# A change to a kernel

A Trainium2 kernel in raw Bass. Each change is traced through the code before it is run; then its result is given, and at the end why.

## The inputs

From the reference program:

~~~python
D_MODEL = 1024
BATCH = 1
SEQ = 256
DEPTH = 2
N_MEM = 256
D_MIX = D_MODEL
CONV_HEADS = 4
CONV_DIM = D_MIX // 4
CONV_WIDTH = 3
REC_HEADS = 4
REC_DIM = D_MIX // 2
REC_HEAD_DIM = REC_DIM // REC_HEADS
REC_EXPAND = 128
REC_FDIM = REC_HEADS * REC_EXPAND
CHUNK = 64
POOL_DIM = D_MIX - CONV_DIM - REC_DIM
POOL_WINDOWS = (2, 4, 8, 16)
POOL_GROUP = POOL_DIM // len(POOL_WINDOWS)
D_IN = 3 * CONV_DIM + 2 * REC_FDIM + 2 * REC_DIM + POOL_DIM
CA_HEADS = 4
CA_HEAD_DIM = D_MODEL // CA_HEADS
D_FF = 2816
ALPHA = (2.0 * DEPTH) ** 0.25
BETA = (8.0 * DEPTH) ** -0.25
LN_EPS = 1e-5
RMS_EPS = 1e-6
DEPTH_2 = 1
PLE_DIM = 256
LRU_WIDTH = D_MODEL
LRU_BLOCKS = 8
LRU_BLOCK = LRU_WIDTH // LRU_BLOCKS
CONV_WIDTH_2 = 4
LRU_C = 8.0
LRU_A_MIN = 0.9
LRU_A_MAX = 0.999
GLA_HEADS = 4
GLA_DK = D_MODEL // 2 // GLA_HEADS
GLA_DV = D_MODEL // GLA_HEADS
GLA_RANK = 16
GLA_TAU = 16.0
GLA_CHUNK = 64
N_EXPERTS = 32
TOP_K = 4
D_FF_2 = D_MODEL
SWIGLU_LIMIT = 7.0
SWIGLU_ALPHA = 1.702
def setup_inputs(seed=0):
    out = dict(first_inputs(seed))
    for name, value in second_inputs(seed + 1).items():
        if name != "x":
            out[name + "_2"] = value
    return out
def setup_inputs(seed=0):
    import zlib
    import numpy as np
    out = dict(_drawn_inputs(seed))
    spreads = {}
    factors = {'rec_norm_g': 4.74,
     'pool_scale': 3.691,
     'ln2_g_2': 8.66,
     'ln2_b_2': 8.146,
     'w_ple_gate_2': 23.656,
     'b_ple_gate_2': 200.0,
     'p_2': 5.97,
     'w_ple_2': 5.932}
    for name, (base, spread) in spreads.items():
        noise = np.random.default_rng([zlib.crc32(name.encode()), seed]).standard_normal(out[name].shape)
        drawn = base * np.exp(spread * noise) if base else spread * noise
        out[name] = __import__('jax').numpy.asarray(drawn.astype(out[name].dtype))
    for name, factor in factors.items():
        out[name] = (out[name] * factor).astype(out[name].dtype)
    return out
~~~

## The kernel

This version passes the check below. Parts that the changes do not touch are left out, as marked.

~~~python
from contextlib import ExitStack, contextmanager
import numpy as np
import concourse.bass as bass
from concourse import mybir
F32 = mybir.dt.float32
F32R = mybir.dt.float32r
U8 = mybir.dt.uint8
ALU = mybir.AluOpType
ACT = mybir.ActivationFunctionType
AX = mybir.AxisListType
P = 128
T = 256
TT = T // P
D = 1024
DT = D // P
# ... lines 16 to 19 left out
RING = 12
SLOT = 2048
ALPHA = (2.0 * LAYERS) ** 0.25
ALPHA2 = 2.0 ** 0.25
LN_EPS = 1e-5
HEADS = 4
# ... lines 26 to 29 left out
CAP = 64
# ... lines 31 to 36 left out
COLS_EVEN_ODD = {"ln1_g_2": 0, "ln1_b_2": 4}
Q, K, PR, SU, FQ, FK, AA, AX_, V, Y = 0, 1024, 2048, 3072, 4096, 5120, 6144, 7168, 7680, 9728
MEMT, KT, VM, CC, UP = 11776, 13824, 15872, 17920, 18432
PU, SA, SB, PM, TC = 8704, 18948, 19492, 20036, 20548
XC, XA, R, IG, TH = 11776, 13824, 13824, 15904, 17952
WORK = 20804
HDH, HDL, MEMH = Q, PR, MEMT
WH, XH, XL, ML = 6, 9, 10, 11
# ... lines 45 to 51 stand in the diff
PTOK, PTURN, PLE = AA, AA + 512, TH
FIRST_PAIR = WH
class Book:
    def __init__(self):
# ... lines 56 to 63 left out
    def __init__(self, book, sem, key, unit=1):
        self.book, self.sem, self.key, self.unit = book, sem, key, unit
        self.n, self.loops = 0, []
    def add(self, name):
        self.n += 1
        assert (self.key, name) not in self.book.place, (self.key, name)
        self.book.place[self.key, name] = (self.n, tuple(self.loops))
        return self.sem
    def at(self, name, plus=0, **iters):
        if self.book.old_place is None:
            return 1
        n, loops = self.book.old_place[self.key, name]
        v = plus + n
        for loop in loops:
            per = self.book.old_per[self.key, loop]
            it = iters[loop] if loop in iters else self.book.iters[loop]
            if per and not (isinstance(it, int) and it == 0):
                v = v + it * per
        return v * self.unit
@contextmanager
def counted(book, eng, name, n, lines, also=None):
    start = [ln.n for ln in lines]
    for ln in lines:
        ln.loops.append(name)
# ... lines 88 to 93 left out
    for ln, s in zip(lines, start):
        ln.loops.pop()
        ln.book.per[ln.key, name] = ln.n - s
        ln.n = s + (ln.n - s) * n
class Fork:
# ... lines 99 to 102 left out
    def end(self, branch, offset):
        for i, ln in enumerate(self.lines):
            self.book.place[ln.key, (self.name, branch)] = (ln.n, ())
            if self.book.old_place is not None:
                ends = [self.book.old_place[ln.key, (self.name, b)][0] for b in ("few", "many")]
                if max(ends) > ln.n:
                    if ln.n > self.start[i]:
                        self.eng.wait_ge(ln.sem, ln.n + offset[i])
                    self.eng.sem_inc(ln.sem, max(ends) - ln.n)
            self.most[i] = max(self.most[i], ln.n)
            ln.n = self.start[i]
    def level(self, branch, ln):
        mark = (self.name, "level")
        self.book.place[ln.key, mark + (branch,)] = (ln.n, ())
        if self.book.old_place is not None:
            most = max(self.book.old_place[ln.key, mark + (b,)][0] for b in ("few", "many"))
            if most > ln.n:
                self.eng.wait_ge(ln.sem, ln.n)
                self.eng.sem_inc(ln.sem, most - ln.n)
                ln.n = most
    def join(self, name=None):
        for ln, n in zip(self.lines, self.most):
# ... lines 125 to 144 left out
def program(nc, book, a):
    book.iters = {}
    with ExitStack() as ctx:
# ... lines 148 to 151 left out
        with nc.sbuf_tensor("ring", [P, RING, SLOT], F32) as ring, nc.sbuf_tensor("work", [P, WORK], F32) as work:
            pass
        ring_halves = [sb(f"ring_halves{i}", [P, SLOT], F32R) for i in range(RING)]
        work_halves, at = {}, 0
# ... lines 156 to 162 left out
        hn = sb("hn", [P, TT, D])
        hT = sb("hT", [P, DT, T])
        ident = sb("ident", [P, P])
# ... lines 166 to 175 left out
        small = sb("small", [P, 64])
# ... lines 177 to 183 left out
        ps = ctx.enter_context(nc.psum_tensor("ps", [P, 8, 512], F32))
        loaded = [line(f"loaded{s}", 16) for s in range(RING + len(EXTRA))]
        used = [line(f"used{s}") for s in range(RING + len(EXTRA))]
        emptied = [line(f"emptied{b}") for b in range(8)]
        pe_full = line("pe_full")
        act_done = line("act_done")
        dve_done = line("dve_done")
# ... lines 191 to 196 left out
        lnp_in = line("lnp_in", 16)
# ... lines 198 to 200 left out
        bias_in = line("bias_in", 16)
# ... lines 202 to 206 left out
        def w(off, size, shape=None, **kw):
            v = work[:, off:off + size]
            return v.rearrange(shape, **kw) if shape else v
# ... lines 210 to 215 left out
        attn = w(AA, 1024, "p (t h s) -> p t h s", t=TT, h=HEADS)
# ... lines 217 to 271 left out
        def _(sp):
            xin = a["x"].rearrange("a (t p) n -> p (a t) n", p=P)
            sp.dma_start(ident[:], a["c_ident"]).then_inc(x_in[0].add("ident"), 16)
            for t in range(TT):
                sp.dma_start(h[:, t, :], xin[:, t, :]).then_inc(x_in[t].add("x"), 16)
            pos, size = [0], [WH]
            def load(name, src, shape, part=P, **kw):
# ... lines 279 to 286 left out
                dst = ring[0:part, s, 0:n]
                if shape:
                    dst = dst.rearrange(shape, **kw)
                sp.wait_ge(used[s].sem, used[s].at(name))
                sp.dma_start(dst, src).then_inc(loaded[s].sem, 16)
            def load_pair(name, second, src):
                n = pos[0] % len(CELLS)
                pos[0] += 2
                s, s2 = CELLS[n], CELLS[n + 1]
                loaded[s].add(name)
                for x, i in ((name, s), (second, s2)):
                    used[i].add(x)
                    slot_of[x] = i
                    sp.wait_ge(used[i].sem, used[i].at(x))
                    plain(sp)
                if s < RING:
                    sp.dma_start(ring[:, s:s + 2, :].rearrange("p s n -> p (s n)"), src).then_inc(loaded[s].sem, 16)
                    return
# ... lines 305 to 317 stand in the diff
            def rows(wt, k0, n=2):
                return wt.rearrange("(k p) n -> p k n", p=P)[:, k0:k0 + n, :]
            def ln_params(tag, g, b, i=0):
                at = LNP[tag[0]]
                sp.wait_ge(h_ready.sem, h_ready.at(("h", before_ln(tag))))
                for half, x in enumerate((g, b)):
                    sp.dma_start(w(at + half * D, D), x[i:i + 1, :].to_broadcast([P, D]))\
                        .then_inc(lnp_in.add((tag, half)), 16)
            def params():
                sp.dma_start(cnt[:], a["c_cnt"]).then_inc(prm.add("cnt"), 16)
                sp.dma_start(brout[:], a["b_router_2"]).then_inc(prm.add("brout"), 16)
                def row(name, b, at):
# ... lines 330 to 332 left out
                    sp.dma_start(work[at:at + v.shape[0], Y + b * P:Y + b * P + P], v)\
# ... lines 334 to 339 left out
                for nm, at in COLS_EVEN_ODD.items():
                    sp.dma_start(work[at:at + 4, Y + 384:Y + 640], a[nm].rearrange("a (k n) -> (a k) n", n=CH))\
# ... lines 342 to 344 left out
                sp.wait_ge(dve_done.sem, dve_done.at("zeros"))
                pool_w = a["pool_w"].rearrange("l g c d -> c (l g) d")
                for L in range(LAYERS):
                    for g in range(4):
                        lo = 64 * (g % 2)
                        sp.dma_start(wpool[lo:lo + 64, L, g // 2, lo:lo + 64], pool_w[:, L * 4 + g, :])\
                            .then_inc(prm.add("all" if (L, g) == (LAYERS - 1, 3) else ("wpool", L, g)), 16)
            lng, lnb = (a[x].rearrange("l j n -> (l j) n") for x in ("ln_g", "ln_b"))
            def ffn(tag, wg, wu, wd):
# ... lines 354 to 365 left out
                if tag[0] == "f2":
                    sp.wait_ge(pe_full.sem, pe_full.at(("sc", 3, L)))
# ... lines 368 to 384 left out
            for L in range(LAYERS):
# ... lines 386 to 408 left out
                sp.wait_ge(pe_full.sem, pe_full.at(("ms", "r", 1, L)))
# ... lines 410 to 441 left out
            sp.wait_ge(dve_done.sem, dve_done.at("scan"))
            ln_params(("A",), a["ln1_g_2"], a["ln1_b_2"])
            sp.dma_start(w(ROUTER, 256, "p (k n) -> p k n", k=4),
                         a["w_router_2"].rearrange("a (k p r) n -> p (a k) (r n)", p=P, r=2))\
                .then_inc(tables.add("router"), 16)
            sp.dma_start(w(BEFORE, 256), a["c_moe"].rearrange("p a n -> p (a n)")).then_inc(tables.add("before"), 16)
            sp.dma_start(w(BUPROWS, 512), a["b_up_2"].rearrange("a e (j n) -> (a e j) n", n=512))\
                .then_inc(tables.add("all"), 16)
            for j in range(4):
                cols2(f"ma{j}", 5136 + CH * j)
            wout2 = a["w_out_2"].rearrange("a k n -> (a k) n")
            for j in range(4):
# ... lines 454 to 459 stand in the diff
            sp.dma_start(w(V, 2048, "p (k n) -> p k n", k=2), rows(a["w_ple_2"].rearrange("a k n -> (a k) n"), 0))\
                .then_inc(ple_in.add("wple"), 16)
            slot_used(sp, "ma3")
            def expert(i, e):
                for k in range(0, DT, 2):
                    load_pair(weight(i, "u", k), weight(i, "u", k + 1), wup[:, e, k // 2, :])
# ... lines 466 to 474 stand in the diff
                    expert(i, e * TURN + i)
            expert(LAST, EXPERTS - 1)
            pos[0], size[0] = 0, RING
# ... lines 478 to 481 left out
            s = pos[0] % RING
            used[s].add("last norm")
            slot_of["last norm"] = s
            sp.wait_ge(used[s].sem, used[s].at("last norm"))
            for i, x in enumerate(("ln2_g_2", "ln2_b_2")):
                sp.dma_start(ring[:, s, i * D:i * D + D], a[x][0:1, :].to_broadcast([P, D]))\
                    .then_inc(loaded[s].add("last norm" if i else "last norm scale"), 16)
            out = a["out"].rearrange("a (t p) n -> p (a t) n", p=P)
            for t in range(TT):
                for half in range(2):
                    c = slice(half * 512, half * 512 + 512)
                    sp.wait_ge(dve_done.sem, dve_done.at(("out", t, half)))
                    sp.dma_start(out[:, t, c], h[:, t, c]).then_inc(out_done.add((t, half)), 16)
            sp.wait_ge(out_done.sem, 64)
        @block.tensor
        def _(pe):
            for s in range(RING + len(EXTRA)):
# ... lines 499 to 501 left out
            def open_bank(b, name):
                emptied[b].add(name)
                pe.wait_ge(emptied[b].sem, emptied[b].at(name))
# ... lines 505 to 512 left out
            def full(mm, name):
                mm.then_inc(pe_full.add(name), 1)
# ... lines 515 to 549 left out
            def transposes(tag, t, src):
# ... lines 551 to 553 left out
                for k in range(DT):
                    if tag != ("x",) and k == 0:
                        pe.wait_ge(dve_done.sem, dve_done.at(("hn half", tag, t)))
# ... lines 557 to 561 left out
            def normed(tag, t):
                pe.wait_ge(dve_done.sem, dve_done.at(("hn", tag, t)))
# ... lines 564 to 684 left out
            def outputs(tag, units, vals):
                per = units // HEADS
                pe.wait_ge(dve_done.sem, dve_done.at(("attn", tag)))
# ... lines 688 to 929 left out
            def router(t):
# ... lines 931 to 933 left out
                for k in range(DT):
                    mm = pe.matmul(ps[:, 2 * t, 0:32], hT[:, k, t * P:t * P + P], w(ROUTER + k * 32, 32),
                                   start=False, stop=(k == DT - 1))
                full(mm, ("router", t))
            def embedding(t, half):
                b = 4 + 2 * t + half
                open_bank(b, ("ple", t, half))
                for kk in range(2):
                    mm = pe.matmul(ps[:, b, :], w(PTURN + kk * T + t * P, P),
                                   w(V + kk * D + half * 512, 512), start=(kk == 0), stop=(kk == 1))
                full(mm, ("ple", t, half))
# ... lines 945 to 947 left out
            for t in range(TT):
                for kt in range(2):
                    mm = pe.transpose(ps[:, 1, kt * T + t * P:kt * T + t * P + P],
                                      w(PTOK + t * 256 + kt * P, P), ident[:])
            full(mm, "ptok")
# ... lines 953 to 956 left out
            transposes(after, 1, hn)
            embedding(0, 1)
            router(1)
            open_bank(3, "bup")
            for r in range(4):
                mm = pe.transpose(ps[:, 3, r * P:r * P + P], work[:, bass.ds(BUPROWS + r, P, step=4)], ident[:])
            full(mm, "bup")
            embedding(1, 0)
            open_bank(0, "pos")
            pe.wait_ge(dve_done.sem, dve_done.at("chosen"))
            chosen = [work[:, CHOSEN + 32 * t:CHOSEN + 32 * t + 32] for t in range(TT)]
            before = w(BEFORE, P)
            for o, terms in ((64, [(ones[:], chosen[0]), (ones[:], chosen[1])]), (0, [(before, chosen[0])]),
                             (32, [(ones[:], chosen[0]), (before, chosen[1])])):
                for i, (lhs, rhs) in enumerate(terms):
# ... lines 972 to 991 stand in the diff
                    open_bank(b, name)
            def whole_rows(name, lhs, is_first, is_last, here=False):
                s = slot_of[name] if here else arrived(name)
                for kk in range(2):
                    for t in range(TT):
                        for half in range(2):
                            mm = pe.matmul(ps[:, 4 + 2 * t + half, :], lhs(kk, t),
                                           cell(s)[:, kk * D + half * 512:kk * D + half * 512 + 512],
                                           start=(is_first and kk == 0), stop=(is_last and kk == 1))
                mm.then_inc(used[s].sem, 1)
            def gather_rows(name):
# ... lines 1003 to 1007 left out
                full(mm, name)
            def combine(name):
                for t in range(TT):
                    for half in range(2):
                        lo = half * CAP
                        mm = pe.matmul(ps[:, 4 + 2 * t + half, :], work[lo:lo + CAP, GGT + t * P:GGT + t * P + P],
                                       work[lo:lo + CAP, YS:YS + 512], start=False, stop=False,
                                       skip_group_check=True)
                    if name == "end few":
                        full(mm, (name, t))
                if name != "end few":
                    full(mm, name)
            def few():
                def gate_up(ph):
                    for x in range(2):
                        open_bank(x, (ph, "gu", x))
                    for k in range(DT):
                        name = weight(ph, "u", k)
                        s = arrived(name) if k % 2 == 0 else slot_of[name]
                        for x in range(2):
                            for lo, c0 in ((0, 0), (CAP, D)):
                                mm = pe.matmul(ps[lo:lo + CAP, x, :],
# ... lines 1030 to 1032 left out
                            if k == DT - 1 and x == 0:
                                full(mm, (ph, "gu", 0))
                        mm.then_inc(used[s].sem, 1)
                def rows_turned(name, turned_name):
                    evacuated(2, name)
                    open_bank(0, turned_name)
                    for b in range(4):
                        mm = pe.transpose(ps[:, 0, b * P:b * P + P],
                                          rows_of[:, bass.ds(CH * (b // 2) + b % 2, P, step=2)], ident[:])
                    full(mm, turned_name)
                def turned(ph, x):
                    pe.wait_ge(emptied[x].sem, emptied[x].at((ph, "gu", x), 1))
                    emptied[x].add((ph, "gut", x))
                    for f in range(4):
                        mm = pe.transpose(ps[:, x, f * P:f * P + P],
                                          gut[:, bass.ds(512 * x + f, P, step=4)], ident[:])
                    full(mm, (ph, "gut", x))
                def gates_turned(ph):
                    open_bank(2, (ph, "GT"))
                    if ph == LAST:
                        pe.wait_ge(dve_done.sem, dve_done.at("last gates"))
                    for t in range(TT):
                        mm = pe.transpose(ps[:, 2, t * P:t * P + P], work[:, GG + t * P:GG + t * P + P], ident[:])
                    full(mm, (ph, "GT"))
                def down(ph):
                    open_bank(3, (ph, "y"))
                    for j in range(4):
# ... lines 1060 to 1063 left out
                        for kk in range(2):
                            f = 2 * j + kk
                            for half in range(2):
                                mm = pe.matmul(ps[half * CAP:half * CAP + CAP, 3, :],
                                               work[:, ACTS + f * CAP:ACTS + f * CAP + CAP],
# ... lines 1069 to 1074 stand in the diff
                    if ph != LAST:
# ... lines 1076 to 1090 stand in the diff
                        expert(i)
                expert(LAST)
                evacuated(3, (LAST, "y"))
                fork.level("few", pe_full)
                combine("end few")
            def many():
                def gate_up(ph, j):
                    for what, bank, c0 in (("g", 2 * (j % 2), 0), ("u", 2 * (j % 2) + 1, D)):
                        open_bank(bank, (ph, "all", what, j))
                        for pt in range(2):
                            o = c0 + 512 * (j // 2) + 2 * (j % 2) + pt
                            for k in range(DT):
# ... lines 1103 to 1105 left out
                                mm = pe.matmul(ps[:, bank, pt * T:pt * T + T], cell(s)[:, bass.ds(o, P, step=4)],
# ... lines 1107 to 1109 left out
                        if (j, what) != (3, "u"):
                            full(mm, (ph, "all", what, j))
# ... lines 1112 to 1116 left out
                def expert(ph):
                    gate_up(ph, 0)
                    gate_up(ph, 1)
                    open_acc((ph, "moe"))
                    down(ph, 0)
                    gate_up(ph, 2)
                    down(ph, 1)
# ... lines 1124 to 1130 stand in the diff
                        expert(i)
                expert(LAST)
                fork.level("many", pe_full)
                for t in range(TT):
                    for half in range(2):
                        b = 4 + 2 * t + half
                        open_bank(b, "summed")
                        mm = pe.matmul(ps[:, b, :], ident[:], hn[:, t, half * 512:half * 512 + 512],
                                       start=True, stop=True)
                    full(mm, ("end many", t))
            def gate_biases(branch):
                row = arrived("bpg")
                for b in range(4):
                    open_bank(b, ("pg", branch))
                    o = 512 * (b % 2)
                    mm = pe.matmul(ps[:, b, :], ones[0:1, :], ring[0:1, row, o:o + 512], start=True, stop=False)
                mm.then_inc(used[row].sem, 1)
            pe.wait_ge(h_ready.sem, h_ready.at(("h", ("A",))))
# ... lines 1149 to 1154 stand in the diff
            n = pe.value_load(most[0:1, 0:1])
            with pe.If(n < CAP + 1):
                few()
                gate_biases("few")
                fork.end("few", [0] * 9)
            with pe.Else():
                many()
                gate_biases("many")
                fork.end("many", [0] * 9)
            fork.join("experts done")
            last = ("B",)
            def gate_part(t, half, j):
                s = slot_of[f"pg{j}"]
                for kk in range(2):
                    mm = pe.matmul(ps[:, 2 * t + half, :], hT[:, 2 * j + kk, t * P:t * P + P],
                                   ring[:, s, kk * D + half * 512:kk * D + half * 512 + 512],
                                   start=False, stop=(j == 3 and kk == 1))
                return mm
            transposes(last, 0, hn)
# ... lines 1174 to 1178 left out
            transposes(last, 1, hn)
# ... lines 1180 to 1183 left out
            full(mm, ("pg", 0))
            turned_copied(last, 1)
            for half in range(2):
                for j in range(4):
                    mm = gate_part(1, half, j)
                full(mm, ("pg", 1, half))
        @block.scalar
        def _(act):
            def done(ins, name):
                ins.then_inc(act_done.add(name), 1)
            def mine(name):
                act.wait_ge(act_done.sem, act_done.at(name))
            def copy_out(bank, dst, src=None):
                nc.scalar.copy(dst, ps[:, bank, :] if src is None else src).then_inc(emptied[bank].sem, 1)
            def pe_group(name):
                act.wait_ge(pe_full.sem, pe_full.at(name))
            def bank_empty(b, name):
                act.wait_ge(emptied[b].sem, emptied[b].at(name, 1))
            def high(name):
                s = slot_of[name]
                act.wait_ge(loaded[s].sem, loaded[s].at(name))
                nc.scalar.copy(high_of(name)[:], ring[:, s, :]).then_inc(hi_done.add(name), 1)
# ... lines 1206 to 1232 left out
            def ln(tag, gname, i, between=None):
                parts = tail_of(tag)
                for t in range(TT):
                    if t == 1 and between:
                        between()
                    act.wait_ge(dve_done.sem, dve_done.at(("var", tag, t)))
                    done(nc.scalar.activation(rstd[:, t:t + 1], mv[:, t, 1:2], ACT.Sqrt, bias=epsc[:, 0:1]),
                         ("std", tag, t))
                    evac_T(tag, t, gname, i)
                    if tag[0] != "A":
                        x_high(tag, t)
                        for name in (parts[:2] if t == 0 else parts[2:]):
                            next_high(name)
            def ffn(tag):
# ... lines 1247 to 1268 left out
                for c in range(1, 11):
# ... lines 1270 to 1275 left out
                    if opening and c == 5:
# ... lines 1277 to 1279 left out
                        nc.scalar.copy(flat[:, 256:288], ps[:, 0, 256:288]).then_inc(emptied[0].sem, 1)
# ... lines 1281 to 1433 left out
            nc.scalar.copy(work[0:16, FQ:FQ + T], ps[0:16, 0, 0:T]).then_inc(emptied[0].sem, 1)
# ... lines 1435 to 1534 left out
            ln(("A",), ("ln1_g_2", "ln1_b_2"), 0, turned_p)
            for t in range(TT):
                act.wait_ge(dve_done.sem, dve_done.at(("rmax", t)))
                done(nc.scalar.activation(work[:, GATES + t * 32:GATES + t * 32 + 32],
                                          work[:, LOGIT + t * 32:LOGIT + t * 32 + 32], ACT.Exp,
                                          bias=small[:, 40 + t:41 + t]), ("rexp", t))
            pe_group("bup")
            nc.scalar.copy(w(BUP, 512, "p (i r) -> p r i", r=4), ps[:, 3, :].rearrange("p (r i) -> p r i", r=4))\
                .then_inc(emptied[3].sem, 1)
            def embedded(t, half):
                pe_group(("ple", t, half))
                copy_out(4 + 2 * t + half, w(PLE + t * D + half * 512, 512))
# ... lines 1547 to 1554 stand in the diff
                    pe_group(name)
                    copy_out(0, w(XG, 512, "p (x b c) -> p b x c", x=2, b=4),
                             ps[:, 0, :].rearrange("p (b x c) -> p b x c", b=4, x=2))
                def expert(ph):
                    pe_group((ph, "gu", 0))
# ... lines 1560 to 1562 left out
                    if ph != LAST:
                        pe_group((ph, "xg"))
# ... lines 1565 to 1570 left out
                        columns_back((ph, "xgt"))
                    pe_group((ph, "GT"))
                    nc.scalar.copy(w(GGT, 256), ps[:, 2, 0:256]).then_inc(emptied[2].sem, 1)
                    slot_used(act, weight(ph, "d", 3))
# ... lines 1575 to 1580 stand in the diff
                    for i in range(1, LAST):
                        expert(i)
                expert(LAST)
            def many():
                def expert(ph):
                    for j in range(4):
                        act.wait_ge(emptied[2 * (j % 2)].sem, emptied[2 * (j % 2)].at((ph, "all", "g", j), 1))
# ... lines 1588 to 1593 stand in the diff
                        expert(i)
                expert(LAST)
            act.wait_ge(dve_done.sem, dve_done.at("most"))
            fork = Fork(book, act, "experts", [act_done])
            n = act.value_load(most[0:1, 0:1])
            with act.If(n < CAP + 1):
                few()
                fork.end("few", [0])
            with act.Else():
                many()
                fork.end("many", [0])
# ... lines 1605 to 1613 left out
            nc.scalar.activation(small[:, 62:63], epsc[:, 0:1], ACT.Sigmoid)
# ... lines 1615 to 1617 left out
            pe_group(("pg", 0))
            gate(0, 0)
            gate(0, 1)
            for half in range(2):
                pe_group(("pg", 1, half))
# ... lines 1623 to 1625 left out
        def _(dve):
            v = nc.vector
            links = [0]
            def done(ins, name):
                ins.then_inc(dve_done.add(name), 1)
            def link(ins):
                links[0] += 1
                name = ("link", links[0])
                ins.then_inc(dve_done.add(name), 1)
                dve.wait_ge(dve_done.sem, dve_done.at(name))
            def mine(name):
                dve.wait_ge(dve_done.sem, dve_done.at(name))
            def pe_group(name):
                dve.wait_ge(pe_full.sem, pe_full.at(name))
            def act_event(name):
                dve.wait_ge(act_done.sem, act_done.at(name))
            def bank_empty(b, name, **iters):
                dve.wait_ge(emptied[b].sem, emptied[b].at(name, 1, **iters))
# ... lines 1644 to 1680 left out
            def ln(tag, gname, i, alpha, between=None):
                parts = tail_of(tag)
                dve.wait_ge(h_ready.sem, h_ready.at(("h", before_ln(tag))))
                for t in range(TT):
                    if t == 0:
                        pe_group(("t0", tag))
                    else:
                        slot_used(dve, parts[2])
                    for half in range(2):
                        c = slice(half * 512, half * 512 + 512)
                        v.scalar_tensor_tensor(out=hn[:, t, c], in0=h[:, t, c], scalar=alpha,
                                               in1=ps[:, 4 + 2 * t + half, :], op0=ALU.mult, op1=ALU.add)\
                            .then_inc(emptied[4 + 2 * t + half].sem, 1)
                    for half in range(2):
                        bank_empty(4 + 2 * t + half, acc_name(tag))
                        ins = v.bn_stats(stat[:, t, half, :], hn[:, t, half * 512:half * 512 + 512])
                    done(ins, ("stats", tag, t))
                    mine(("stats", tag, t))
                    normalise_rows(tag, t)
                    if t == 1 and between:
                        between()
                    evac_T(tag, t, gname, i)
                    if tag[0] != "A":
                        x_low(tag, t)
                if tag[0] != "A":
                    for name in parts:
                        next_low(name)
# ... lines 1708 to 2000 left out
            def inverse(j):
                bank_empty(6 + j, ("ms", "g", j))
                link(v.reciprocal(work[:, Q + 512 * j:Q + 512 * j + 512], work[:, Q + 512 * j:Q + 512 * j + 512]))
# ... lines 2004 to 2006 left out
            for j in range(2):
                mine(("ga", j))
                times("ma", j)
            for j in range(4):
# ... lines 2011 to 2017 left out
                bank_empty(obank("g", j), ("O", "g", j))
                x = work[:, FQ + 512 * j:FQ + 512 * j + 512]
                link(v.tensor_tensor(x, x, hn[:].rearrange("p t n -> p (t n)")[:, 512 * j:512 * j + 512], ALU.mult))
                if j >= 2:
                    mine(("ga", j))
                    times("ma", j)
                mine(("ma", j))
                done(v.tensor_tensor(work[:, Y + 512 * j:Y + 512 * j + 512], x,
                                     work[:, XC + 512 * j:XC + 512 * j + 512], ALU.add), ("y", "g", j))
            def best(t):
                lg, top, at = w(LOGIT + 32 * t, 32), w(TOP + 16 * t, 8), w(TOP + 16 * t + 8, 8)
                chosen = w(CHOSEN + 32 * t, 32)
                pe_group(("router", t))
                v.tensor_copy(lg, ps[:, 2 * t, 0:32]).then_inc(emptied[2 * t].sem, 1)
                bank_empty(2 * t, ("router", t))
                link(v.max(top, lg))
                done(v.tensor_scalar(small[:, 40 + t:41 + t], w(TOP + 16 * t, 1), -1.0, None, ALU.mult), ("rmax", t))
                link(v.max_index(top_at[:, t, :], top, lg))
                link(v.tensor_copy(at, top_at[:, t, :]))
                link(v.tensor_scalar(chosen, w(IOTA, 32), w(TOP + 16 * t + 8, 1), None, ALU.is_equal))
                for j in range(1, TOPK):
                    ins = v.scalar_tensor_tensor(out=chosen, in0=w(IOTA, 32), scalar=w(TOP + 16 * t + 8 + j, 1),
                                                 in1=chosen, op0=ALU.is_equal, op1=ALU.add)
# ... lines 2041 to 2073 stand in the diff
                    v.tensor_copy(hn[:, t, half * 512:half * 512 + 512], ps[:, b, :]).then_inc(emptied[b].sem, 1)
                link(v.memset(small[:, 63:64], 0.0))
            def at_expert(i, at, n=1):
                return work[:, bass.ds(i + at, n)] if not isinstance(i, int) else work[:, at + i:at + i + n]
            def of_expert(i, o):
                return [at_expert(i, at + 32 * o) for at in (POS, CHOSEN, GATES)]
            def select(i, name):
                for t in range(TT):
                    pos, chosen, _ = of_expert(i, t)
# ... lines 2083 to 2088 stand in the diff
                    for t in range(TT):
                        pos, _, gate = of_expert(e, t)
                        ins = v.tensor_scalar(w(GG + t * P, P), w(IOTA, P), pos, gate, ALU.is_equal, ALU.mult)
                    if ph == LAST:
                        done(ins, "last gates")
                    else:
                        select(e + 1, (ph, "sel"))
                    for x in range(2):
                        pe_group((ph, "gut", x))
                        bg, bu = (at_expert(e * 16, BUP + o + 4 * x, 4).rearrange("p (f o) -> p f o", o=1)
# ... lines 2099 to 2105 left out
                        bank_empty(x, (ph, "gut", x))
# ... lines 2107 to 2109 left out
                        done(v.tensor_tensor(w(ACTS + 256 * x, 256), uh, w(SG + 256 * x, 256), ALU.mult),
                             (ph, "acts", x))
                expert(HEAD, 0)
                with counted(book, dve, "few", TURNS, [dve_done, sel_ready], "e") as e:
# ... lines 2114 to 2116 left out
            def many():
                pe_group("bd")
                dve.wait_ge(h_ready.sem, h_ready.at(("h", ("A",))))
                mine("rows")
                biases_out()
                def swish(ph, e, j):
                    g = 2 * (j % 2)
                    gh, uh, sg = (w(o, 512) for o in (GH, UH, SG))
                    if j:
                        mine((ph, "act", j - 1))
# ... lines 2127 to 2191 left out
            dve.wait_ge(h_ready.sem, h_ready.at(("h", ("A",))))
# ... lines 2193 to 2218 left out
        def _(pool):
            g = nc.gpsimd
            def done(ins, name):
                ins.then_inc(pool_done.add(name), 1)
            def link(ins):
                name = ("link", pool_done.n)
                ins.then_inc(pool_done.add(name), 1)
                pool.wait_ge(pool_done.sem, pool_done.at(name))
            def residual(tag):
                at = LNP[tag[0]]
                pool.wait_ge(lnp_in.sem, lnp_in.at((tag, 1)))
                if tag[0] not in ("A", "B"):
                    pool.wait_ge(dve_done.sem, dve_done.at(("xlow", tag, 1)))
                for t in range(1 if tag[0] == "A" else TT):
                    pool.wait_ge(dve_done.sem, dve_done.at(("hn", tag, t)))
# ... lines 2234 to 2242 left out
            for L in range(LAYERS):
# ... lines 2244 to 2262 left out
                def mean(x, lo, kt):
                    link(g.tensor_scalar(pm[lo:lo + 64, kt, :], x[lo:lo + 64, kt, 16:272], cnt[lo:lo + 64, kt, 16:17],
                                         None, ALU.mult))
                    link(g.tensor_tensor(pm[lo:lo + 64, kt, 0:16], x[lo:lo + 64, kt, 16:32], cnt[lo:lo + 64, kt, 0:16],
# ... lines 2267 to 2277 left out
            gob = hn[:].rearrange("p t n -> p (t n)")
            for j in range(4):
                pool.wait_ge(emptied[j % 2].sem, emptied[j % 2].at(f"mb{j}", 1))
                x = gob[:, 512 * j:512 * j + 512]
                done(g.tensor_tensor(x, x, work[:, TH + 512 * (j % 2):TH + 512 * (j % 2) + 512], ALU.mult), ("mb", j))
# ... lines 2283 to 2289 stand in the diff
_SHAPES = {}
_INS = ['x', 'mem', 'ffn1_gate', 'ffn1_up', 'ffn1_down', 'w_in', 'conv_w', 'rec_lb', 'rec_norm_g', 'pool_w',
        'pool_scale', 'w_out', 'ca_q', 'ca_k', 'ca_v', 'ca_o', 'ffn2_gate', 'ffn2_up', 'ffn2_down', 'ln_g', 'ln_b',
        'p_2', 'w_in_2', 'conv_w_2', 'conv_b_2', 'lru_w_r_2', 'lru_b_r_2', 'lru_w_i_2', 'lru_b_i_2', 'lru_lambda_2',
        'gla_w_gate_2', 'gla_b_gate_2', 'gla_norm_g_2', 'w_out_2', 'ln1_g_2', 'ln1_b_2', 'w_router_2', 'b_router_2',
        'w_up_2', 'b_up_2', 'w_down_2', 'b_down_2', 'ln2_g_2', 'ln2_b_2', 'w_ple_2', 'w_ple_gate_2', 'b_ple_gate_2']
# ... lines 2296 to 2308 left out
def kernel(**inputs):
# ... lines 2310 to 2314 left out
    for _ in range(3):
# ... lines 2316 to 2318 left out
        a["out"] = nc.dram_tensor("out_0_dram", (1, T, D), F32, kind="ExternalOutput").ap()
# ... lines 2320 to 2323 left out
~~~

## The check

Each version is built for the chip and then run in the instruction-level simulator with its race detector on. The run must end, and the outputs must be finite and agree with the reference within bounds. A version can fail by a data race, a semaphore race, a deadlock, NaN or inf, wrong values, a read of memory that it has not written, or a refusal by the build. The simulator fills memory that was never written with NaN and refuses most reads of bytes that still belong to an earlier tile.

## Change 1, to the kernel above

~~~diff
--- before.py
+++ after.py
@@ -45,7 +45,7 @@
 LNP = {0: KT, 1: PR, 2: KT, 3: IG, "A": IG, "B": IG}
 BDOWN, BUPROWS, ROUTER, BEFORE = 5120, TH + 1024, 20000, 20256
 EXTRA = (1024, Y, XC, IG, V, R)
-CELLS = (6, 7, 8, 9, 10, 11, 0, 1, 12, 13, 2, 3, 4, 5, 14, 15, 16, 17)
+CELLS = (6, 7, 8, 9, 10, 11, 0, 1, 14, 17, 12, 13, 2, 3, 4, 5, 16, 15)
 TURN = len(CELLS) // 6
 TURNS = (EXPERTS - 2) // TURN
 HEAD, LAST = 0, TURN + 1
@@ -305,13 +305,16 @@
                 if s == RING:
                     slot_used(sp, "w2o3")
                 elif s == RING + 2:
+                    sp.wait_ge(dve_done.sem, dve_done.at(("y", "g", 3)))
+                else:
+                    sp.wait_ge(pe_full.sem, pe_full.at(("ple", 1, 1)))
                     sp.wait_ge(h_ready.sem, h_ready.at(("h", ("A",))))
                     sp.wait_ge(dve_done.sem, dve_done.at("rows"))
+                lo, step = EXTRA[s - RING], EXTRA[s2 - RING] - EXTRA[s - RING]
+                if lo + 2 * step <= WORK:
+                    dst = w(lo, 2 * step, "p (s n) -> p s n", s=2)[:, :, 0:SLOT]
                 else:
-                    sp.wait_ge(pe_full.sem, pe_full.at(("ple", 1, 1)))
-                    sp.wait_ge(dve_done.sem, dve_done.at(("y", "g", 3)))
-                lo, step = EXTRA[s - RING], EXTRA[s2 - RING] - EXTRA[s - RING]
-                dst = w(lo, 2 * step, "p (s n) -> p s n", s=2)[:, :, 0:SLOT]
+                    dst = w(lo, 3 * step // 2, "p (s n) -> p s n", s=3)[:, bass.ds(0, 2, step=2), 0:SLOT]
                 sp.dma_start(dst, src.rearrange("p (s n) -> p s n", s=2)).then_inc(loaded[s].sem, 16)
             def columns(wt, c0):
                 return wt.rearrange("(k p) n -> p k n", p=P)[:, :, c0:c0 + CH]
@@ -454,6 +457,9 @@
                 load(f"w2o{j}", rows(wout2, 2 * j), "p (k n) -> p k n", k=2)
             wup = a["w_up_2"].rearrange("a e (k p r) n -> p (a e) k (r n)", p=P, r=2)
             wdn = a["w_down_2"].rearrange("a e (j p r) n -> p (a e) j (r n)", p=P, r=4)
+            sp.wait_ge(dve_done.sem, dve_done.at(("attn", "g")))
+            sp.dma_start(work[0:32, BDOWN:BDOWN + 1024], a["b_down_2"].rearrange("a e n -> (a e) n"))\
+                .then_inc(bias_in.add("bdown"), 16)
             sp.wait_ge(pe_full.sem, pe_full.at(("O", "g", 3)))
             sp.dma_start(w(PTOK, 512, "p (t n) -> p t n", t=TT),
                          a["p_2"].rearrange("l a (t p) n -> p (l a t) n", p=P)).then_inc(ple_in.add("ptok"), 16)
@@ -466,9 +472,6 @@
                 for j in range(0, 4, 2):
                     load_pair(weight(i, "d", j), weight(i, "d", j + 1), wdn[:, e, j // 2, :])
             pos[0] = 0
-            sp.wait_ge(dve_done.sem, dve_done.at(("y", "g", 3)))
-            sp.dma_start(work[0:32, BDOWN:BDOWN + 1024], a["b_down_2"].rearrange("a e n -> (a e) n"))\
-                .then_inc(bias_in.add("bdown"), 16)
             expert(HEAD, 0)
             with counted(book, sp, "e", TURNS, loaded + used) as e:
                 for i in range(1, LAST):
@@ -972,20 +975,14 @@
                     mm = pe.matmul(ps[:, 0, o:o + 32], lhs, rhs, start=(i == 0), stop=(i == len(terms) - 1))
             full(mm, "pos")
             embedding(1, 1)
-            open_bank(1, "gT")
-            pe.wait_ge(dve_done.sem, dve_done.at("gates"))
-            for t in range(TT):
-                mm = pe.transpose(ps[0:32, 1, t * P:t * P + P], work[:, GATES + t * 32:GATES + t * 32 + 32], ident[:])
-            full(mm, "gT")
-            def expert_biases(branch):
+            def expert_bias(branch, n):
                 evacuated(1, "gT")
                 pe.wait_ge(bias_in.sem, bias_in.at("bdown"))
-                for t in range(TT):
-                    for half in range(2):
-                        open_bank(4 + 2 * t + half, ("bd", branch))
-                        mm = pe.matmul(ps[:, 4 + 2 * t + half, :], work[0:32, GT + t * P:GT + t * P + P],
-                                       work[0:32, BDOWN + half * 512:BDOWN + half * 512 + 512], start=True, stop=True)
-                if branch == "many":
+                t, half = n // 2, n % 2
+                open_bank(4 + n, ("bd", branch))
+                mm = pe.matmul(ps[:, 4 + n, :], work[0:32, GT + t * P:GT + t * P + P],
+                               work[0:32, BDOWN + half * 512:BDOWN + half * 512 + 512], start=True, stop=True)
+                if (branch, n) == ("many", 3):
                     full(mm, "bd")
             def open_acc(name):
                 for b in range(4, 8):
@@ -1069,6 +1066,9 @@
                                                cell(s)[:, kk * D + half * 512:kk * D + half * 512 + 512],
                                                start=(f == 0), stop=(f == DT - 1))
                         mm.then_inc(used[s].sem, 1)
+                        if (ph, j) == (HEAD, 1):
+                            for n in (1, 2, 3):
+                                expert_bias("few", n)
                 def expert(ph):
                     gate_up(ph)
                     turned(ph, 0)
@@ -1076,15 +1076,14 @@
                         pe.wait_ge(sel_ready.sem, sel_ready.at((ph, "sel")))
                         gather_rows((ph, "xg"))
                     turned(ph, 1)
-                    if ph == HEAD:
-                        expert_biases("few")
-                    else:
+                    if ph != HEAD:
                         combine((ph, "back"))
                     if ph != LAST:
                         rows_turned((ph, "xg"), (ph, "xgt"))
                     gates_turned(ph)
                     down(ph)
                 rows_turned("xg0", "xgt0")
+                expert_bias("few", 0)
                 expert(HEAD)
                 with counted(book, pe, "few", TURNS, emptied + [pe_full], "e"):
                     for i in range(1, LAST):
@@ -1124,7 +1123,8 @@
                     gate_up(ph, 3)
                     down(ph, 2)
                     down(ph, 3)
-                expert_biases("many")
+                for n in range(4):
+                    expert_bias("many", n)
                 expert(HEAD)
                 with counted(book, pe, "many", TURNS, emptied + [pe_full], "e"):
                     for i in range(1, LAST):
@@ -1149,6 +1149,11 @@
             pe.wait_ge(dve_done.sem, dve_done.at("rows"))
             pe.wait_ge(sel_ready.sem, sel_ready.at("sel0"))
             gather_rows("xg0")
+            open_bank(1, "gT")
+            pe.wait_ge(dve_done.sem, dve_done.at("gates"))
+            for t in range(TT):
+                mm = pe.transpose(ps[0:32, 1, t * P:t * P + P], work[:, GATES + t * 32:GATES + t * 32 + 32], ident[:])
+            full(mm, "gT")
             pe.wait_ge(dve_done.sem, dve_done.at("most"))
             lines = emptied + [pe_full]
             fork = Fork(book, pe, "experts", lines)
@@ -1547,8 +1552,6 @@
             embedded(0, 0)
             embedded(0, 1)
             embedded(1, 0)
-            pe_group("gT")
-            nc.scalar.copy(work[0:32, GT:GT + T], ps[0:32, 1, 0:T]).then_inc(emptied[1].sem, 1)
             embedded(1, 1)
             def few():
                 def columns_back(name):
@@ -1575,6 +1578,8 @@
                     copy_out(3, w(YS, 512))
                 pe_group("xg0")
                 copy_out(2, rows_of)
+                pe_group("gT")
+                nc.scalar.copy(work[0:32, GT:GT + T], ps[0:32, 1, 0:T]).then_inc(emptied[1].sem, 1)
                 columns_back("xgt0")
                 expert(HEAD)
                 with counted(book, act, "few", TURNS, [act_done], "e"):
@@ -1588,6 +1593,8 @@
                         done(nc.scalar.activation(w(SG, 512), w(GH, 512), ACT.Sigmoid, scale=SIG_ALPHA), (ph, "sg", j))
                 pe_group("xg0")
                 act.sem_inc(emptied[2].sem, 1)
+                pe_group("gT")
+                nc.scalar.copy(work[0:32, GT:GT + T], ps[0:32, 1, 0:T]).then_inc(emptied[1].sem, 1)
                 expert(HEAD)
                 with counted(book, act, "many", TURNS, [act_done], "e"):
                     for i in range(1, LAST):
@@ -2041,33 +2048,22 @@
                     if j < TOPK - 1:
                         link(ins)
                 return ins
-            def first_half():
+            def scale_second():
                 dve.wait_ge(tables.sem, tables.at("all"))
-            ln(("A",), ("ln1_g_2", "ln1_b_2"), 0, ALPHA2, first_half)
+                dve.wait_ge(lnp_in.sem, lnp_in.at((("A",), 1)))
+                mine(("hn", ("A",), 1))
+                done(v.tensor_tensor(h[:, 1, :], hn[:, 1, :], w(LNP["A"], D), ALU.mult), "scaled")
+            ln(("A",), ("ln1_g_2", "ln1_b_2"), 0, ALPHA2, scale_second)
             link(best(0))
-            mine(("hn", ("A",), 1))
-            dve.wait_ge(lnp_in.sem, lnp_in.at((("A",), 1)))
-            done(v.tensor_tensor(h[:, 1, :], hn[:, 1, :], w(LNP["A"], D), ALU.mult), "scaled")
             done(best(1), "chosen")
-            mine("chosen")
-            for t in range(TT):
-                act_event(("rexp", t))
-            link(v.tensor_tensor(w(GATES, 64), w(GATES, 64), w(CHOSEN, 64), ALU.mult))
-            link(v.tensor_reduce(small[:, 42:44], w(GATES, 64, "p (t e) -> p t e", t=TT), AX.X, ALU.add))
-            link(v.reciprocal(small[:, 42:44], small[:, 42:44]))
-            for t in range(TT):
-                x = work[:, GATES + 32 * t:GATES + 32 * t + 32]
-                ins = v.tensor_scalar(x, x, small[:, 42 + t:43 + t], None, ALU.mult)
-            done(ins, "gates")
             mine("scaled")
             done(v.tensor_tensor(h[:, 1, :], h[:, 1, :], w(LNP["A"] + D, D), ALU.add), "rows")
+            mine("chosen")
             pe_group("pos")
             link(v.tensor_reduce(small[:, 44:45], ps[:, 0, 64:96], AX.X, ALU.max))
             done(v.tensor_copy(most[:], small[:, 44:45]), "most")
             v.tensor_copy(w(POS, 64), ps[:, 0, 0:64]).then_inc(emptied[0].sem, 1)
             bank_empty(0, "pos")
-            mine("gates")
-            bank_empty(3, "bup")
             def biases_out():
                 for b in range(4, 8):
                     t, half = (b - 4) // 2, b % 2
@@ -2083,6 +2079,17 @@
                     ins = v.tensor_scalar(w(GS + t * CAP, CAP), w(IOTA, CAP), pos, chosen, ALU.is_equal, ALU.mult)
                 ins.then_inc(sel_ready.add(name), 1)
             select(0, "sel0")
+            for t in range(TT):
+                act_event(("rexp", t))
+            link(v.tensor_tensor(w(GATES, 64), w(GATES, 64), w(CHOSEN, 64), ALU.mult))
+            link(v.tensor_reduce(small[:, 42:44], w(GATES, 64, "p (t e) -> p t e", t=TT), AX.X, ALU.add))
+            link(v.reciprocal(small[:, 42:44], small[:, 42:44]))
+            for t in range(TT):
+                x = work[:, GATES + 32 * t:GATES + 32 * t + 32]
+                ins = v.tensor_scalar(x, x, small[:, 42 + t:43 + t], None, ALU.mult)
+            done(ins, "gates")
+            mine("gates")
+            bank_empty(3, "bup")
             def few():
                 def expert(ph, e):
                     dve.wait_ge(pe_full.sem, pe_full.at((ph, "gut", 0), -1))
@@ -2283,7 +2290,7 @@
             residual(("A",))
 LOGIT, CHOSEN, GATES, GT, POS, GS, GG, TOP = 0, 64, 128, 192, 448, 640, 768, 20512
 IOTA = BEFORE + P
-BUP, ACTS, XG, YS, GGT = 3072, 3584, 4096, 4608, 5120
+BUP, ACTS, XG, YS, GGT = 3072, 3584, 4096, 4608, ROUTER
 GH, UH, SG = 6144, 6656, 7168
 ACTT, SGB = 3584, 11776
 GUT = ACTT
~~~

### Trace

1. The hunks, in order.
 - `CELLS`: the pairs become (14,17), (12,13), (16,15); work offsets 11776/13824, 1024/9728, 7680/15904.
 - `load_pair`: two of the three wait sets are reassigned, and a three-way `dst` form is added.
 - SP: the `bdown` DMA into `work[0:32, 5120:6144]` moves ahead of the wait on `("O","g",3)`; its wait changes from `("y","g",3)` to `("attn","g")`.
 - PE: `expert_biases` becomes `expert_bias(branch, n)`, banks 4 to 7; in `few`, n=0 runs before HEAD and n=1..3 inside `down`; in `many`, all four run first. The `gT` transpose (bank 1) moves after `gather_rows("xg0")`.
 - ACT: the `gT` copy moves into both branches.
 - DVE: "scaled" moves into `ln`'s `between`; the gates chain and the `bup` wait move after `select(0, "sel0")`.
 - `GGT` moves from 5120 to ROUTER (20000).

2. Cell offsets. Slots 12..17 are 1024, 9728, 11776, 15904, 7680, 13824.
 - (14,17): step 2048, 11776+4096=15872 ≤ 20804, two-way form.
 - (12,13): step 8704, 1024+17408=18432, two-way form hitting 1024 and 9728.
 - (16,15): step 8224, 7680+16448=24128 > 20804, so the three-way form applies: width 12336, thirds of 4112, thirds 0 and 2 at 7680 and 15904, window end 20016. Each third holds 2048 columns.
 Does `bass.ds(0, 2, step=2)` on a size-3 axis overrun? Its last index is 2. The kernel also uses `bass.ds(CH * (b // 2) + b % 2, P, step=2)`, whose last index from 257 is 511, so the slice names elements inside the axis. Closed.

3. Rotation. TURN=3, TURNS=10, LAST=4. One expert takes 12 cells. HEAD has u = 6,7,8,9,10,11,0,1 and d = 14,17,12,13. Expert 1 starts at index 12: u = 2,3,4,5,16,15,6,7, d = 8..11. Expert 2 starts at index 24%18=6, expert 3 at 0. One turn is 36 cells, twice 18, so every trip and LAST begin at index 12. Pairs stay aligned. Closed.

4. Waits of the pairs. Pair (14,17) waits `("y","g",3)`; the last printed XC read is `work[:, XC + 512 * j...]` in that very instruction. Later readers of R are not printed; the region carries no later name among the printed lines. Pair (12,13) waits `slot_used(sp, "w2o3")` and follows (14,17) on SP. Pair (16,15) waits `("ple",1,1)` for V, which `embedding` reads, plus `h_ready` and "rows" for IG, which holds `LNP["A"]`. Each printed user is covered.

5. The moved `bdown` load:
 `sp.wait_ge(dve_done.sem, dve_done.at(("attn", "g")))` then `sp.dma_start(work[0:32, BDOWN:BDOWN + 1024], ...)`.
 BDOWN is 5120, so columns 5120..6143 on partitions 0..31. That is FK. Is it idle after `("attn","g")`? In the DVE loop `for j in range(4)`, `x = work[:, FQ + 512 * j:FQ + 512 * j + 512]` with FQ = 4096:
 - j=0: 4096..4607
 - j=1: 4608..5119
 - j=2: 5120..5631
 - j=3: 5632..6143
 The j=2 and j=3 tiles are exactly the destination. `v.tensor_tensor(x, x, hn...)` reads and writes them on all partitions, and the `("y","g",j)` add reads them again.

6. Which comes first, `("attn","g")` or that loop? `outputs(tag)` on PE waits `("attn", tag)` before its matmuls; the loop waits `bank_empty(obank("g", j), ("O", "g", j))`, the emptying of those matmuls' banks. So `("attn","g")` precedes every trip, and reaching its count says nothing of j=2 or j=3.

7. Does another SP wait cover it? Before the DMA come the `w2o0..3` loads, each waiting for `used` of its slot's earlier tenant. With `size` at WH=6 the tenants of w2o2 and w2o3 are ma0 and ma1. The y trips j=2 and j=3 also need `mine(("ga", j))`, `times("ma", j)` and `mine(("ma", j))`, so use of ma0 or ma1 does not imply them. No weight loaded into the ring before w2o in the queue is used after y, either. The waits `("O","g",3)` and `slot_used(sp, "ma3")` come after the DMA in SP order, so they do not hold it.

8. Could the order run the other way, with DVE waiting for the DMA? The DMA signals only `bias_in`; the printed waiter is PE in `expert_bias`, much later. The DVE loop has no wait on it. Lines 2011 to 2017 are left out, but a wait there for a bias the loop does not use would make no sense, and the old position came after `("y","g",3)`. The Trainium skill's page on DMA says the ordering a kernel author has is the completion semaphore, and its architecture page that engines run in parallel and synchronize only through semaphores. So an SP-issued write and DVE reads and writes of 5120..6143, partitions 0..31, are unordered. This is a data race; it would also corrupt y for j=2,3 or the bias rows if they met in time.

9. The remaining places. `gT`: PE waits "gates", DVE produces it after `sel0` from `("rexp",t)`, which ACT produces earlier; no cycle. ACT copies GT in each branch before PE's `evacuated(1, "gT")` can matter: in `few`, ACT needs only "xg0" and "gT", both issued before PE's fork. In `many` the same. Closed.

10. `expert_bias` in `down`: bank 3 is mid-group while banks 5, 6, 7 are written. The Trainium skill's PSUM page puts the zero region of a first matmul at one bank, so the y group keeps its bits. The first `combine` runs in expert 1, after all four banks are started. `GGT` at 20000..20255 replaces router weights last read by `router(1)`; BEFORE begins at 20256, PLE ends at 20000. BDOWN, now read later in HEAD, is no longer overlaid by GGT. Closed.

11. DVE: "scaled" waits `mine(("hn", ("A",), 1))` and `lnp_in`, then "rows" waits `mine("scaled")`. `mine("chosen")` stays before the gates product, and the `bup` wait still precedes the branches. No fault.

12. Weighing. The cell tables, fork counts and GGT move hold on the printed lines. The `bdown` load is released by `("attn","g")` although DVE still uses 5120..6143 as `x` for j=2 and j=3. No order exists on any schedule, so the race detector should meet it before outputs are compared. Forecast: a data race.

Verdict before the run: it fails with a data race (chance of passing: 4 in 100).

### Result

The version failed with a data race.

~~~text
RaceCondition: Single-core race (core 0)
WRITE(work) without proper synchronization with prior op WRITE(work) that updates bias_in to 16, but this WRITE only waited on bias_in >= 0. The prior op is SDMA packets on HWDGE queue of SP (qSPDynamicHW) engines 0,1,2,3,4,5,6,7,8,9,10,11,12,13,14,15 (#285 on engine 0).
Prior Instruction I-587 :  SP DMACopy wait:S[dve_done]>=315 out=[dt.float32@work_set+5120:[[20804, 32], [1, 1024]]] in=[dt.float32@in_b_down_2_dram_set:[[1024, 32], [1, 1024]]] queue=qSPDynamicHW mode=Copy oob_is_err=True cce_op=AluOpType.bypass single_packet=False ant_dge_precooked=True  update:S[bias_in]+=16
Current Instruction I-15941 : DVE TensorScalarPtr out=[dt.float32@work_set+5120:[[20804, 128], [1, 256]]] in=[dt.float32@ps_set+2048:[[4096, 128], [1, 256]], dt.float32@cols_set+228:[[384, 128], [1, 1]], dt.float32@work_set+512:[[20804, 128], [1, 256]]] op0=AluOpType.mult reverse0=False op1=AluOpType.mult reverse1=False apply_transpose=False is_tensor_scalar_addr=False is_scalar_tensor_tensor=True is_tensor_tensor_scan=False negate_second_output=False 
~~~

## Trying a fix

Steps 5 to 8 found it: I-587 is the `bdown` load, released at `dve_done` 315 by `("attn","g")`; I-15941 is a DVE write into slice j=2 at 5120. The wait must name the last user, `("y","g",3)`; the new place can stay.

~~~diff
--- before.py
+++ after.py
@@ -458,5 +458,5 @@
             wup = a["w_up_2"].rearrange("a e (k p r) n -> p (a e) k (r n)", p=P, r=2)
             wdn = a["w_down_2"].rearrange("a e (j p r) n -> p (a e) j (r n)", p=P, r=4)
-            sp.wait_ge(dve_done.sem, dve_done.at(("attn", "g")))
+            sp.wait_ge(dve_done.sem, dve_done.at(("y", "g", 3)))
             sp.dma_start(work[0:32, BDOWN:BDOWN + 1024], a["b_down_2"].rearrange("a e n -> (a e) n"))\
                 .then_inc(bias_in.add("bdown"), 16)
~~~

The last `y` add follows every product on columns 5120 to 6143, so the load lands after them. The new risk is a deadlock: SP now holds `PTOK` and `w_ple_2` back until `y` is done. Their printed readers, the `ptok` transposes and `embedding`, likely come after the matmuls that `y` needs, all of whose weights are queued earlier. A second race in the new cell order could still have been hidden. Chance of passing: 83 in 100.

The patched version passed the check.

The run confirms that waiting for `("y","g",3)` removes the race and that the feared deadlock does not occur; it was not run on a chip. The patch cures the fault. It gives up the overlap of the `PTOK` and `w_ple_2` loads with the last `y` work, since SP issues in order; putting the `bdown` load after those two would free them. That their readers come late was a guess at left-out lines.

## Why change 1 failed

The rule comes from the Trainium skill's architecture page: engines run in parallel and synchronize only through semaphores. A load into a reused buffer must therefore be ordered after every access that another engine makes for the old tenant, by its own wait or by one that already implies it; an earlier event of that engine does not give that order.

Before the change the `BDOWN` load stood behind `dve_done.at(("y", "g", 3))`, the add that reads the last `x`. The change gave it an event that DVE counts before the output loop starts.

The DVE write that the message shows is likely the evacuation of trip j=2 ahead of the printed multiply, in left-out lines.

A chip could be harmed, depending on timing: `x` written after the load leaves wrong bias rows, and a load landing between the `x` write and its use corrupts y (not run).

The trace in hindsight. The forecast was right, by the right cause. Steps 5 and 6 decided it: the j=2 and j=3 tiles against the load's columns, and `("attn","g")` counted before the loop. The reported instruction is probably an evacuation in left-out lines, a write the trace did not name, though of a tile it named. Step 8 guessed that no hidden wait stood there; `bias_in >= 0` settles that. The patched version keeps every hunk of the change except that one wait, so its pass supports steps 2 to 4 and 9 to 11 under the simulator for the branch that the run took, though no run tested a hunk alone. The trace named no second fault, and none showed.

To carry over. When a load into a reused buffer is moved earlier and its wait weakened, list every later write and read of those columns by the old tenant under its other name, here `FQ + 512 * j` against `BDOWN`, and check that the load is ordered after all of them, by the new wait or by another that holds it.
